# A change to a kernel

A Trainium2 kernel in raw Bass. Each change is traced through the code before it is run; then its result is given, and at the end why.

## The inputs

From the reference program:

~~~python
D_MODEL = 1024
BATCH = 1
SEQ = 2048
DEPTH = 2
DEC_BATCH = 1
DEC_SEQ = 32
PAST_LEN = 512
CHUNK = 64
EPS = 1e-6
H_A = 4
DK_A = 64
DV_A = 128
GATE_RANK_A = 16
GATE_NORM_A = 16.0
W_A = H_A * DV_A
H_B = 8
KVH_B = 2
G_B = H_B // KVH_B
HD_B = 64
W_B = H_B * HD_B
WINDOW = 128
WINDOW_CHUNKS = WINDOW // CHUNK
N_BUCKETS = 32
MAX_DISTANCE = 128
D_INNER_C = 2 * D_MODEL
P_C = 64
H_C = D_INNER_C // P_C
G_C = 4
HPG_C = H_C // G_C
N_C = 128
CONV_W = 4
CONV_DIM = D_INNER_C + 2 * G_C * N_C
N_AB = (DEPTH + 1) // 2
N_CL = DEPTH // 2
SPLIT_AB = (H_A * DK_A, H_A * DK_A, W_A, GATE_RANK_A, W_A, W_B, KVH_B * HD_B, KVH_B * HD_B, W_B)
D_IN_AB = 2 * H_A * DK_A + 2 * W_A + GATE_RANK_A + 2 * W_B + 2 * KVH_B * HD_B
SPLIT_C = (D_INNER_C, CONV_DIM, H_C)
D_IN_C = D_INNER_C + CONV_DIM + H_C
kernel_name = 'hybrid_gla_swa_ssd_stream_step'
F32 = jnp.float32
_drawn_inputs = setup_inputs
def setup_inputs(seed: int = 0) -> dict:
    key = jax.random.key(seed)
    ks = jax.random.split(key, 32)
    def nrm(i, shape, scale):
        return jax.random.normal(ks[i], shape, F32) * scale
    win_rows = min(WINDOW, PAST_LEN)
    dt0 = jnp.exp(jax.random.uniform(ks[20], (N_CL, H_C), F32) * (math.log(0.1) - math.log(0.001)) + math.log(0.001))
    dt_bias = dt0 + jnp.log(-jnp.expm1(-dt0))
    return {
        'x_prompt': nrm(0, (BATCH, SEQ, D_MODEL), 1.0),
        'x_sample': nrm(1, (DEC_BATCH, DEC_SEQ, D_MODEL), 1.0),
        'cache_swa_k': nrm(2, (N_AB, DEC_BATCH, win_rows, KVH_B, HD_B), 1.0),
        'cache_swa_v': nrm(3, (N_AB, DEC_BATCH, win_rows, KVH_B, HD_B), 1.0),
        'state_gla': nrm(4, (N_AB, DEC_BATCH, H_A, DK_A, DV_A), 0.5),
        'state_ssd': nrm(5, (N_CL, DEC_BATCH, H_C, P_C, N_C), 0.5),
        'state_conv': nrm(6, (N_CL, DEC_BATCH, CONV_W - 1, CONV_DIM), 1.0),
        'rms_g': 1.0 + nrm(7, (DEPTH, D_MODEL), 0.02),
        'w_in_ab': nrm(8, (N_AB, D_MODEL, D_IN_AB), D_MODEL ** -0.5),
        'w_gate_up_a': nrm(9, (N_AB, GATE_RANK_A, H_A * DK_A), GATE_RANK_A ** -0.5),
        'b_gate_a': nrm(10, (N_AB, H_A * DK_A), 0.1),
        'g_out_a': 1.0 + nrm(11, (N_AB, DV_A), 0.02),
        'g_q_b': 1.0 + nrm(12, (N_AB, HD_B), 0.02),
        'g_k_b': 1.0 + nrm(13, (N_AB, HD_B), 0.02),
        'sink_b': nrm(14, (N_AB, H_B), 0.5),
        'rel_bias': nrm(15, (N_BUCKETS, H_B), 0.5),
        'w_out_ab': nrm(16, (N_AB, W_A + W_B, D_MODEL), (W_A + W_B) ** -0.5),
        'w_in_c': nrm(17, (N_CL, D_MODEL, D_IN_C), D_MODEL ** -0.5),
        'conv_w_c': nrm(18, (N_CL, CONV_W, CONV_DIM), CONV_W ** -0.5),
        'conv_b_c': nrm(19, (N_CL, CONV_DIM), 0.02),
        'dt_bias_c': dt_bias,
        'a_log_c': jnp.log(jax.random.uniform(ks[21], (N_CL, H_C), F32, 1.0, 16.0)),
        'd_skip_c': 1.0 + nrm(22, (N_CL, H_C), 0.1),
        'g_y_c': 1.0 + nrm(23, (N_CL, D_INNER_C), 0.02),
        'w_out_c': nrm(24, (N_CL, D_INNER_C, D_MODEL), D_INNER_C ** -0.5),
    }
def setup_inputs(seed=0):
    import zlib
    import numpy as np
    out = dict(_drawn_inputs(seed))
    spreads = {}
    factors = {'g_out_a': 4.422, 'g_q_b': 8.0, 'g_k_b': 2.836, 'sink_b': 8.0, 'g_y_c': 4.055}
    for name, (base, spread) in spreads.items():
        noise = np.random.default_rng([zlib.crc32(name.encode()), seed]).standard_normal(out[name].shape)
        drawn = base * np.exp(spread * noise) if base else spread * noise
        out[name] = jnp.asarray(drawn.astype(out[name].dtype))
    for name, factor in factors.items():
        out[name] = (out[name] * factor).astype(out[name].dtype)
    return out
~~~

## The kernel

This version passes the check below. Parts that the changes do not touch are left out, as marked.

~~~python
from contextlib import ExitStack
import numpy as np
import concourse.bass as bass
from concourse import mybir
ALU = mybir.AluOpType
ACT = mybir.ActivationFunctionType
AX = mybir.AxisListType
F32 = mybir.dt.float32
U32 = mybir.dt.uint32
P = 128
DM = 1024
KT = DM // P
SEQ, DEC = 2048, 32
NT = 1 + SEQ // P
EPS = 1e-6
HA, DK, DV, RANK = 4, 64, 128, 16
HB, KVH, HD = 8, 2, 64
NBUCK, WIN = 32, 128
GC, HPG, PC, NC, HC = 4, 8, 64, 128, 32
DI = 2048
GW = DI // GC
CONV = DI + 2 * GC * NC
CT = CONV // P
# ... lines 24 to 40 left out
V_RMS0, V_RMS1, V_BG, V_GO, V_GQ, V_CB, V_GY = 0, 8, 16, 18, 19, 20, 44
V_ROWS = 60
def names(nc, phase, text):
    return {n: nc.alloc_semaphore(f"{phase}_{n}") for n in text.split()}
# ... lines 45 to 47 left out
class Chain:
    def __init__(self, eng, sem):
        self.eng, self.sem, self.base, self.k = eng, sem, 0, 0
    def tile(self, t):
        if not isinstance(t, int) or t > 0:
            if not hasattr(self, "per"):
                self.per = self.k
            self.base = t * self.per
        self.k = 0
# ... lines 57 to 60 left out
def prev(eng, sem, t, n=1):
    if not isinstance(t, int) or t > 0:
        eng.wait_ge(sem, n * t)
def bc(ap, n):
    a, b = ap.shape
    return ap.unsqueeze(2).to_broadcast([a, b, n])
def program(nc, a, o):
    ctx = ExitStack()
    with ctx:
        psum = [ctx.enter_context(nc.psum_tensor(f"bank{i}", [P, 512], F32)) for i in range(8)]
        def sb(name, shape, stack=ctx):
            return stack.enter_context(nc.sbuf_tensor(name, shape, F32))
        c = {}
        c["ident"] = sb("ident", [P, P])
        c["causal"] = sb("causal", [P, P])
        c["vec"] = sb("vec", [P, V_ROWS])
        c["convw"] = sb("convw", [P, TAPS * CT])
        c["convs"] = sb("convs", [P, 3 * CT])
# ... lines 79 to 81 left out
        c["dskip"] = sb("dskip", [P, HC])
# ... lines 83 to 88 left out
        d["hT"] = nc.dram_tensor("h1T", [NT, P, KT * P], F32).ap()
        d["dtok"] = nc.dram_tensor("dtok", [NT, P, 2 * HC], F32).ap()
        d["acT"] = nc.dram_tensor("acT", [NT, HC, P], F32).ap()
        d["yT"] = nc.dram_tensor("yT", [NT, P, DI // P, P], F32).ap()
# ... lines 93 to 100 left out
def setup(nc, a, c, d, w, psum):
    with ExitStack() as ctx:
        def sb(name, shape):
            return ctx.enter_context(nc.sbuf_tensor(name, shape, F32))
        rows = sb("rows", [V_ROWS, P])
# ... lines 106 to 118 left out
        def _(sp):
            r128 = "(r p) -> r p"
            for dst, src in (
# ... lines 122 to 139 left out
                (c["ident"][:, :], a["c_ident"]),
                (c["causal"][:, :], a["c_causal"]),
                (c["ones"][:, :], a["c_ones"]),
            ):
                sp.dma_start(dst, src).then_inc(s["params_in"], 16)
# ... lines 145 to 151 left out
        def _(dve):
            dve.wait_ge(s["params_in"], 16 * n_in)
            nc.vector.tensor_copy(trep[:, :, :], bc(table[:, :], P)).then_inc(s["table_spread"], 1)
            for h in range(HB):
                dve.wait_ge(s["offsets_full"], h + 1)
                nc.vector.tensor_copy(frep[:, h, :], psum[h][:, 0:REL]).then_inc(s["offsets_copied"], 1)
# ... lines 158 to 163 stand in the diff
            nc.vector.tensor_tensor(w["bias"][:, :, :], w["bias"][:, :, :],
                                    band[:, :].unsqueeze(1).to_broadcast([P, HB, 2 * P]), ALU.add).then_inc(s["set_dve"], 1)
            dve.wait_ge(s["set_dve"], 1)
            nc.vector.tensor_copy(w["bprev"][:, :, :], w["bias"][:, :, 0:P])
            dve.wait_ge(s["cols_copied"], 1)
            nc.vector.tensor_scalar(c["vec"][:, V_GQ:V_GQ + 1], c["vec"][:, V_GQ:V_GQ + 1], HD ** -0.5, None, ALU.mult)
        @block.scalar
        def _(act):
            act.wait_ge(s["params_in"], 16 * n_in)
            nc.scalar.activation(c["acol"][:, :], alog[:, :], ACT.Exp).then_inc(s["exp_a"], 1)
        @block.tensor
        def _(pe):
# ... lines 176 to 179 left out
            for k, (src, n) in enumerate(((rows, V_ROWS), (wrows, TAPS * CT), (srows, 3 * CT))):
                pe.wait_ge(s["offsets_copied"], k + 1)
                nc.tensor.transpose(psum[k][:, 0:n], src[:, :], c["ident"][0:n, 0:n]).then_inc(s["cols_full"], 1)
    return s
def layer_ab(nc, a, o, c, d, w, psum, ctx):
    def sb(name, shape):
        return ctx.enter_context(nc.sbuf_tensor(name, shape, F32))
# ... lines 187 to 193 left out
    hT = sb("hT", [P, KT, P])
# ... lines 195 to 219 left out
    st = sb("st", [P, 64])
    st2 = sb("st2", [P, 64])
    st3 = sb("st3", [P, 32])
    S = [sb("S_sample", [P, 2, DV]), sb("S_prompt", [P, 2, DV])]
# ... lines 224 to 226 left out
    dtok = sb("dtok_t", [P, 2 * HC])
    with ExitStack() as stack:
# ... lines 229 to 248 left out
        def rows(t):
            return DEC if is_sample(t) else P
        def steps(eng, start, step, end):
            start()
            step(0, True)
            with eng.Fori(1, NT - 2) as t:
                step(t, True)
            step(NT - 2, False)
            end()
# ... lines 258 to 295 left out
            def step(t, more):
                if more:
                    load_x(t + 2, xp[t + 1])
                residual(t, a["x_sample"][0] if is_sample(t) else xp[t - 1])
                stores(t)
            def end():
                step(NT - 1, False)
# ... lines 303 to 320 left out
                pool.sem_inc(s["pool_step"], 1)
                nc.gpsimd.tensor_copy(kz[:, :, :, 0:P], kz[:, :, :, P:2 * P]).then_inc(s["kv_shifted"], 1)
                pool.wait_ge(s["sc_added"], 4 * t + 4)
                pool.sem_inc(s["pool_step"], 1)
# ... lines 325 to 329 left out
                pool.sem_inc(s["pool_step"], 1)
# ... lines 331 to 335 left out
        def _(act):
# ... lines 337 to 378 left out
            def softmax(t):
# ... lines 380 to 383 left out
                for h in range(HB):
                    ins = A(sc[0:R, h, 0:nk], sc[0:R, h, 0:nk], ACT.Exp, bias=st2[0:R, 8 + h:9 + h],
                            accum_out=st2[0:R, 16 + h:17 + h])
# ... lines 387 to 400 left out
            def norm_x1(t):
                R = rows(t)
                cn.tile(t)
# ... lines 404 to 414 left out
            def time_step(t):
# ... lines 416 to 421 left out
                A(dtw[:, 1, 0:R], dtw[:, 1, 0:R], ACT.Ln, bias=1.0).then_inc(s["dt_ln"], 1)
            def q_squares(t):
                R = rows(t)
                act.wait_ge(s["qb_full"], t + 1)
                A(qn[0:R, :], B_QB[0:R, :], ACT.Square).then_inc(s["qb_sq"], 1)
            def window_in(t):
# ... lines 428 to 430 left out
                A(sqk[0:R, :], B_KV[0:R, 0:P], ACT.Square).then_inc(s["kv_sq"], 1)
# ... lines 432 to 434 left out
                A(vcur[0:R, :], B_KV[0:R, P:2 * P], ACT.Copy).then_inc(s["v_copied"], 1)
                act.wait_ge(s["qb_var"], t + 1)
                cq(A(st[0:R, 34:44], st[0:R, 24:34], ACT.Ln))
                A(st[0:R, 44:54], st[0:R, 34:44], ACT.Exp, scale=-0.5).then_inc(s["qb_ln"], 1)
                act.wait_ge(s["zb_full"], t + 1)
                A(zb[0:R, :], B_ZB[0:R, :], ACT.Exp, scale=-1.0).then_inc(s["zb_exp"], 1)
            def gla_core(t):
# ... lines 442 to 444 left out
                A(kd[0:R, :, :], B_KD[0:R, 0:2 * P].rearrange("p (j k) -> p j k", j=2), ACT.Copy).then_inc(s["kd_copied"], 1)
                act.wait_ge(s["o_full"], t + 1)
                for h in range(HA):
                    ins = A(sc[0:R, 0, 0:DV], B_O[0:R, h * DV:(h + 1) * DV], ACT.Square, accum_out=st[0:R, 8 + h:9 + h])
# ... lines 449 to 452 left out
                co(A(st[0:R, 16:20], st[0:R, 12:16], ACT.Ln))
                A(st[0:R, 20:24], st[0:R, 16:20], ACT.Exp, scale=-0.5).then_inc(s["o_ln"], 1)
                act.wait_ge(s["ktr_full"], t + 1)
                kp = B_KT[:, 0:KVH * P].rearrange("p (j r) -> p j r", j=KVH)
# ... lines 457 to 462 stand in the diff
                A(kz[HD:P, :, 1, 0:P], psum[7][HD:P, 0:KVH * P].rearrange("p (j r) -> p j r", j=KVH), ACT.Copy).then_inc(s["kcache_kept"], 1)
                norm_x(0)
                gate_low(0)
                gla_in(0)
# ... lines 467 to 470 left out
            def step(t, more):
# ... lines 472 to 482 left out
            def end():
                softmax(NT - 1)
                window_out(NT - 1)
                norm_x1(NT - 1)
                time_step(NT - 1)
            steps(act, start, step, end)
        @block.vector
        def _(dve):
            V = nc.vector
            cx, cg, cz, co, cq, ck, cb, cm, cd, cn, cdt = (Chain(dve, x) for x in (
# ... lines 493 to 563 left out
            def window_out(t):
# ... lines 565 to 577 left out
                for half in range(2):
                    dve.wait_ge(s["pv_full"], 2 * t + half + 1)
                    zh = zb[0:R, 256 * half:256 * half + 256].rearrange("p (h v) -> p h v", h=4)
# ... lines 581 to 705 left out
            def end():
                scores(NT - 1)
                turned_oa(NT - 1)
                window_out(NT - 1)
                norm_x1(NT - 1)
                turned_x1(NT - 1)
                time_step(NT - 1)
                time_step_tok(NT - 1)
            steps(dve, start, step, end)
        @block.tensor
        def _(pe):
# ... lines 717 to 811 left out
            def gate(t):
                prev(pe, s["x1_made"], t)
                project(B_ZB, 512, ZB, rows(t), s["zb_full"])
            def cores(t):
# ... lines 816 to 855 left out
                for pr in range(4):
# ... lines 857 to 861 left out
                    M(out[:, :, 0:nk], qT[:, pr, 0:R], kz[:, pr // 2, :, 0:nk], start=True, stop=True).then_inc(s["sc_full"], 1)
# ... lines 863 to 866 left out
            def start():
# ... lines 868 to 878 left out
                gate(0)
                turn_x(1)
                cores(0)
            def step(t, more):
# ... lines 883 to 888 left out
                gate(t + 1)
# ... lines 890 to 892 left out
            def end():
                window_out(NT - 1)
                layer1_in(NT - 1)
                time_step(NT - 1)
            steps(pe, start, step, end)
    return s
def layer_c(nc, a, o, c, d, psum):
    with ExitStack() as ctx:
# ... lines 901 to 912 stand in the diff
        bt = sb("b_tok", [P, P])
# ... lines 914 to 919 stand in the diff
        yT = sb("yT_t", [P, 4, P])
        ST = sb("ST", [P, GW])
        s0 = sb("s0", [P, 4, NC])
        srow = sb("srow", [P, 4, NC])
# ... lines 924 to 973 stand in the diff
            def first_state(g):
# ... lines 975 to 1013 stand in the diff
                        copy(c["tails"][:, 0, :, ct:ct + hi - lo].rearrange("p j c -> p c j"), ub[:, lo:hi, R:R + 3])
# ... lines 1015 to 1203 stand in the diff
        def sb(name, shape):
            return ctx.enter_context(nc.sbuf_tensor(name, shape, F32))
        w = sb("wout_c", [P, DI // P, DM])
        yT = [sb(f"yT_in{i}", [P, DI // P, P]) for i in range(2)]
        x1 = [sb(f"x1_in{i}", [P, DM]) for i in range(2)]
        tl = [sb(f"tail{i}", [3 * CT, P]) for i in range(2)]
# ... lines 1210 to 1216 left out
        def _(sp):
            wv = a["w_out_c"][0].rearrange("(k p) n -> p k n", p=P)
            def load(t, i, R=P):
                if not isinstance(t, int) or t > 1:
                    sp.wait_ge(sum_out[i], 8 * nth(t - 2, i))
                sp.dma_start(yT[i][:, :, 0:R], d["yT"][t][:, :, 0:R]).then_inc(y_in[i], 16)
                sp.dma_start(x1[i][0:R, :], d["x1"][t][0:R, :]).then_inc(y_in[i], 16)
            def store(t, i, dst, R=P):
                sp.wait_ge(s["sum_made"], 2 * t + 2)
                sp.dma_start(dst, x1[i][0:R, :]).then_inc(sum_out[i], 16)
# ... lines 1227 to 1245 left out
        def over_tiles(eng, tile):
            tile(0, 0, DEC)
            with eng.Fori(1, NT, 2) as t:
                tile(t, 1, P)
                tile(t + 1, 0, P)
# ... lines 1251 to 1255 left out
            def tile(t, i, R):
                dve.wait_ge(y_in[i], 16 * nth(t, i))
                for n in range(2):
                    dve.wait_ge(s["sum_full"], 2 * t + n + 1)
                    nc.vector.tensor_tensor(x1[i][0:R, 512 * n:512 * n + 512], x1[i][0:R, 512 * n:512 * n + 512],
                                            psum[2 * i + n][0:R, :], ALU.add).then_inc(s["sum_made"], 1)
# ... lines 1262 to 1267 left out
            def tile(t, i, R):
                pe.wait_ge(y_in[i], 16 * nth(t, i))
                if not isinstance(t, int) or t > 1:
                    pe.wait_ge(s["sum_made"], 2 * t - 2)
                for n in range(2):
                    for k in range(DI // P):
                        ins = nc.tensor.matmul(psum[2 * i + n][0:R, :], yT[i][:, k, 0:R], w[:, k, 512 * n:512 * n + 512],
                                               start=(k == 0), stop=(k == DI // P - 1))
                    ins.then_inc(s["sum_full"], 1)
# ... lines 1277 to 1285 left out
def constants():
    q, k = np.arange(P), np.arange(2 * P)
    n = 2 * P - 1 - np.arange(REL)
    half, exact = NBUCK // 2, NBUCK // 4
# ... lines 1290 to 1308 left out
    ins = {n: nc.dram_tensor(f"in_{n}", v.shape, F32, kind="ExternalInput").ap() for n, v in arrays.items()}
# ... lines 1310 to 1313 left out
~~~

## The check

Each version is built for the chip and then run in the instruction-level simulator with its race detector on. The run must end, and the outputs must be finite and agree with the reference within bounds. A version can fail by a data race, a semaphore race, a deadlock, NaN or inf, wrong values, a read of memory that it has not written, or a refusal by the build. The simulator fills memory that was never written with NaN and refuses most reads of bytes that still belong to an earlier tile.

## Change 1, to the kernel above

~~~diff
--- before.py
+++ after.py
@@ -158,6 +158,9 @@
             for k, (dst, n) in enumerate(((c["vec"], V_ROWS), (c["convw"], TAPS * CT), (c["convs"], 3 * CT))):
                 dve.wait_ge(s["cols_full"], k + 1)
                 nc.vector.tensor_copy(dst[:, :], psum[k][:, 0:n]).then_inc(s["cols_copied"], 1)
+            dve.wait_ge(s["cols_copied"], 3)
+            nc.vector.tensor_scalar(c["convw"][:, :], c["convw"][:, :], 0.5, None, ALU.mult)
+            nc.vector.tensor_scalar(c["vec"][:, V_CB:V_CB + CT], c["vec"][:, V_CB:V_CB + CT], 0.5, None, ALU.mult)
             dve.wait_ge(s["exp_a"], 1)
             nc.vector.tensor_scalar(c["acol"][:, :], c["acol"][:, :], -1.0, None, ALU.mult)
             dve.wait_ge(s["bias_in"], 16)
@@ -457,6 +460,7 @@
                 A(kz[0:HD, :, 0, P:P + R], kp[0:HD, :, 0:R], ACT.Copy)
                 A(kz[HD:P, :, 1, P:P + R], kp[HD:P, :, 0:R], ACT.Copy).then_inc(s["kz_made"], 1)
             def start():
+                act.preload_act_table_set("natural_log_exp_and_others")
                 act.wait_ge(s["init0"], 5)
                 act.wait_ge(s["kcache_full"], 1)
                 A(kz[0:HD, :, 0, 0:P], psum[7][0:HD, 0:KVH * P].rearrange("p (j r) -> p j r", j=KVH), ACT.Copy)
@@ -901,12 +905,12 @@
         def sb(name, shape):
             return ctx.enter_context(nc.sbuf_tensor(name, shape, F32))
         wg = [sb(f"w_group{i}", [P, KT, CG]) for i in range(2)]
-        hT = sb("hT_c", [P, KT, P])
+        hT = [sb(f"hT_c{i}", [P, KT, P]) for i in range(2)]
         acb = sb("acb", [P, HPG, P])
         dtk = sb("dtk", [P, 2 * HPG])
         ub = sb("u", [P, 6, 3 + P])
         acc = sb("conv_acc", [P, 6, P])
-        sig = sb("conv_sig", [P, 6, P])
+        th = sb("conv_tanh", [P, 6, P])
         ed = sb("ed", [P, HPG, P])
         mt = sb("mt", [P, HPG, P])
         cbm = sb("cbm", [P, P])
@@ -914,6 +918,8 @@
         xdt = sb("xdt", [P, GW])
         xw = sb("xw", [P, GW])
         xd = sb("xd", [P, GW])
+        zh = sb("z_half", [P, GW])
+        zt = sb("z_tanh", [P, GW])
         zs = sb("zs", [P, GW])
         yb = sb("yb", [P, GW])
         yn = sb("yn", [P, GW])
@@ -924,50 +930,62 @@
         eac = sb("eac", [P, HPG])
         eal = sb("eal", [P, HPG])
         st = sb("st_c", [P, 8])
-        s = names(nc, "c", """w_in0 w_in1 h_in ac_in s0_in act_chain dve_chain pool_chain pool_step tail_set
-            xbc_full u_made conv0_made conv_made sig_exp xc_made z_full z_exp
-            ed_made e_made xtr_full btr_full bt_made cb_full cbm_made m_made xdt_made xw_made eac_made
-            inter_full intra_full intra_used sup_full st_new
+        s = names(nc, "c", """w_in0 w_in1 h_in0 h_in1 ac_in s0_in act_norm dve_conv dve_y dve_w dve_norm pool_chain pool_step tail_set
+            xbc0_full xbc1_full u0_made u1_made conv0_made conv_made x_tanh xc_made z_full z_taken zs_made
+            ed_made e_made xtr_full btr_full bt_made cb_full cbm_made m_made xdt_made xd_made xw_made eac_made
+            inter_full inter_used intra_full intra_used sup_full st_new
             yb_made y_sq y_var y_ln y_rstd yn_made ytr_full yT_made y_out
             s0_full exp_full srow_made state_out""")
         block = ctx.enter_context(nc.Block())
-        def rows(t):
-            return DEC if isinstance(t, int) and t == 0 else P
-        def st_before(g, t):
-            return 19 * g + (1 if isinstance(t, int) and t == 0 else t + 2)
-        def over_tiles(eng, tile, before=None, between=None, after=None):
+        (B_X, B_BC, B_Z, B_YT, B_XT, B_CB, B_INTER, B_INTRA, B_SUP, B_STATE) = (
+            psum[0], psum[1], psum[2], psum[3], psum[4], psum[5], psum[6], (psum[7], psum[5]), psum[4], psum[3])
+        class Unit:
+            def __init__(self, g, t, odd=0):
+                self.g, self.t, self.u = g, t, NT * g + t
+                self.sample = isinstance(t, int) and t == 0
+                self.last = isinstance(t, int) and t == NT - 1
+                self.R = DEC if self.sample else P
+                self.buf = (g + (t if isinstance(t, int) else odd)) % 2
+                self.st_before = 19 * g + (1 if self.sample else t + 2)
+                self.nth2 = self.u + 2 - self.buf
+        def done(eng, sem, x, n=1):
+            if x is not None:
+                eng.wait_ge(sem, n * (x.u + 1))
+        def steps(eng, start, step, end):
+            start(Unit(0, 0))
             for g in range(GC):
-                if before:
-                    before(g)
-                tile(g, 0)
-                if between:
-                    between(g)
-                with eng.Fori(1, NT) as t:
-                    tile(g, t)
-                if after:
-                    after(g)
+                step(Unit(g, 0), Unit(g, 1), Unit(g - 1, NT - 1) if g else None)
+                step(Unit(g, 1), Unit(g, 2), Unit(g, 0))
+                with eng.Fori(2, NT - 3, 2) as t:
+                    for i in range(2):
+                        step(Unit(g, t + i, i), Unit(g, t + i + 1, i + 1), Unit(g, t + i - 1, i + 1))
+                for t in range(NT - 3, NT - 1):
+                    step(Unit(g, t), Unit(g, t + 1), Unit(g, t - 1))
+                step(Unit(g, NT - 1), Unit(g + 1, 0) if g + 1 < GC else None, Unit(g, NT - 2))
+            end(Unit(GC - 1, NT - 1))
         @block.sync
         def _(sp):
             def weights(g):
                 wv = a["w_in_c"][0].rearrange("(k p) n -> p k n", p=P)
                 if g >= 2:
                     sp.wait_ge(s["z_full"], NT * (g - 1))
+                    sp.wait_ge(s["xbc1_full"], NT * (g - 1))
                 for dst, src, n in ((0, ZC + g * GW, GW), (GW, XC + g * GW, GW), (2 * GW, BC + g * NC, NC), (2 * GW + NC, CC + g * NC, NC)):
                     sp.dma_start(wg[g % 2][:, :, dst:dst + n], wv[:, :, src:src + n]).then_inc(
                         (s["w_in0"], s["w_in1"])[g % 2], 16)
-            def load(g, t):
-                R, u = rows(t), NT * g + t
-                prev(sp, s["z_full"], u)
-                sp.dma_start(hT[:, :, 0:R], d["hT"][t].rearrange("p (k r) -> p k r", k=KT)[:, :, 0:R]).then_inc(s["h_in"], 16)
-                prev(sp, s["ed_made"], u)
-                prev(sp, s["eac_made"], u)
-                prev(sp, s["xdt_made"], u)
-                sp.dma_start(acb[:, :, 0:R], d["acT"][t][g * HPG:(g + 1) * HPG, 0:R].partition_broadcast(P)).then_inc(s["ac_in"], 16)
-                sp.dma_start(dtk[0:R, :], d["dtok"][t][0:R, 2 * HPG * g:2 * HPG * (g + 1)]).then_inc(s["ac_in"], 16)
-            def store(g, t):
-                R, u = rows(t), NT * g + t
-                sp.wait_ge(s["yT_made"], u + 1)
-                sp.dma_start(d["yT"][t][:, 4 * g:4 * g + 4, 0:R], yT[:, :, 0:R]).then_inc(s["y_out"], 16)
+            def load_h(x, before):
+                done(sp, s["xbc1_full"], before)
+                sp.dma_start(hT[x.buf][:, :, 0:x.R], d["hT"][x.t].rearrange("p (k r) -> p k r", k=KT)[:, :, 0:x.R]).then_inc(
+                    (s["h_in0"], s["h_in1"])[x.buf], 16)
+            def load_ac(x, before):
+                done(sp, s["ed_made"], before)
+                done(sp, s["eac_made"], before)
+                done(sp, s["xdt_made"], before)
+                sp.dma_start(acb[:, :, 0:x.R], d["acT"][x.t][x.g * HPG:(x.g + 1) * HPG, 0:x.R].partition_broadcast(P)).then_inc(s["ac_in"], 16)
+                sp.dma_start(dtk[0:x.R, :], d["dtok"][x.t][0:x.R, 2 * HPG * x.g:2 * HPG * (x.g + 1)]).then_inc(s["ac_in"], 16)
+            def store(x):
+                done(sp, s["yT_made"], x)
+                sp.dma_start(d["yT"][x.t][:, 4 * x.g:4 * x.g + 4, 0:x.R], yT[:, :, 0:x.R]).then_inc(s["y_out"], 16)
             def state(g, k, dst):
                 sp.wait_ge(s["srow_made"], 2 * g + k + 1)
                 sp.dma_start(dst[0, 0, g * HPG:(g + 1) * HPG].rearrange("(q h) p n -> (h p) q n", h=2), srow[:, :, :]).then_inc(s["state_out"], 16)
@@ -975,39 +993,40 @@
                 if g:
                     sp.wait_ge(s["s0_full"], g)
                 sp.dma_start(s0[:, :, :], a["state_ssd"][0, 0, g * HPG:(g + 1) * HPG].rearrange("(q h) p n -> (h p) q n", h=2)).then_inc(s["s0_in"], 16)
-            first_state(0)
-            load(0, 0)
-            weights(0)
-            weights(1)
-            for g in range(GC):
-                load(g, 1)
-                store(g, 0)
-                state(g, 0, o["ssd_sample"])
-                with sp.Fori(1, NT - 1) as t:
-                    load(g, t + 1)
-                    store(g, t)
-                if g + 1 < GC:
-                    first_state(g + 1)
-                    load(g + 1, 0)
-                store(g, NT - 1)
-                state(g, 1, o["ssd_prompt"])
-                if g + 2 < GC:
-                    weights(g + 2)
+            def start(first):
+                first_state(0)
+                load_h(first, None)
+                load_ac(first, None)
+                weights(0)
+                load_h(Unit(0, 1), None)
+                weights(1)
+            def step(cur, nxt, prv):
+                if nxt is not None and not nxt.last:
+                    load_h(Unit(nxt.g, nxt.t + 1, 1 - nxt.buf + nxt.g), cur)
+                elif nxt is not None and nxt.g + 1 < GC:
+                    load_h(Unit(nxt.g + 1, 0), cur)
+                if prv is not None:
+                    store(prv)
+                if nxt is not None:
+                    load_ac(nxt, cur)
+                if cur.sample:
+                    state(cur.g, 0, o["ssd_sample"])
+                    if cur.g + 1 < GC:
+                        first_state(cur.g + 1)
+                if cur.last:
+                    state(cur.g, 1, o["ssd_prompt"])
+                    if cur.g + 2 < GC:
+                        weights(cur.g + 2)
+            steps(sp, start, step, store)
             sp.wait_ge(s["y_out"], 16 * GC * NT)
             sp.wait_ge(s["state_out"], 32 * GC)
         @block.gpsimd
         def _(pool):
-            link = Chain(pool, s["pool_chain"])
             copy = nc.gpsimd.tensor_copy
             parts = lambda g: ((0, 4, 4 * g), (4, 5, 16 + g), (5, 6, 20 + g))
-            def before(g):
-                for lo, hi, ct in parts(g):
-                    src = c["convs"][:, :].rearrange("p (j c) -> p c j", j=3)[:, ct:ct + hi - lo, :]
-                    ins = copy(ub[:, lo:hi, 0:3], src)
-                ins.then_inc(s["tail_set"], 1)
             def tile(g, t):
-                R, u = rows(t), NT * g + t
-                pool.wait_ge(s["conv_made"], u + 1)
+                R = DEC if isinstance(t, int) else P
+                pool.wait_ge(s["conv_made"], NT * g + t + 1)
                 pool.sem_inc(s["pool_step"], 1)
                 if isinstance(t, int):
                     for lo, hi, ct in parts(g):
@@ -1015,189 +1034,281 @@
                     nc.gpsimd.memset(ub[:, :, 0:3], 0.0).then_inc(s["tail_set"], 1)
                 else:
                     copy(ub[:, :, 0:3], ub[:, :, R:R + 3]).then_inc(s["tail_set"], 1)
-            def after(g):
+            for g in range(GC):
+                for lo, hi, ct in parts(g):
+                    src = c["convs"][:, :].rearrange("p (j c) -> p c j", j=3)[:, ct:ct + hi - lo, :]
+                    ins = copy(ub[:, lo:hi, 0:3], src)
+                ins.then_inc(s["tail_set"], 1)
+                tile(g, 0)
+                with pool.Fori(1, NT) as t:
+                    tile(g, t)
                 pool.wait_ge(s["tail_set"], 18 * (g + 1))
                 for lo, hi, ct in parts(g):
                     ins = copy(c["tails"][:, 1, :, ct:ct + hi - lo].rearrange("p j c -> p c j"), ub[:, lo:hi, 0:3])
                 ins.then_inc(s["pool_chain"], 1)
                 pool.wait_ge(s["pool_chain"], g + 1)
-            over_tiles(pool, tile, before, None, after)
         @block.scalar
         def _(act):
-            link = Chain(act, s["act_chain"])
+            link = Chain(act, s["act_norm"])
             A = nc.scalar.activation
-            def tile(g, t):
-                R, u = rows(t), NT * g + t
-                link.tile(u)
-                act.wait_ge(s["ac_in"], 32 * u + 32)
-                prev(act, s["yb_made"], u)
-                A(eac[0:R, :], dtk[0:R, HPG:2 * HPG], ACT.Exp)
-                A(eal[:, :], acb[:, :, R - 1], ACT.Exp).then_inc(s["eac_made"], 1)
-                act.wait_ge(s["tail_set"], 18 * g + t + 1)
-                act.wait_ge(s["xbc_full"], 2 * u + 1)
-                A(ub[:, 0:4, 3:3 + R], psum[0][:, :].rearrange("p (j r) -> p j r", j=4)[:, :, 0:R], ACT.Copy)
-                act.wait_ge(s["xbc_full"], 2 * u + 2)
-                A(ub[:, 4:6, 3:3 + R], psum[1][:, 0:2 * P].rearrange("p (j r) -> p j r", j=2)[:, :, 0:R], ACT.Copy).then_inc(s["u_made"], 1)
-                act.wait_ge(s["u_made"], u + 1)
-                prev(act, s["sup_full"], u)
+            def gate(x, before):
+                done(act, s["z_full"], x)
+                done(act, s["zs_made"], before)
+                A(zt[0:x.R, :], B_Z[0:x.R, :], ACT.Tanh, scale=0.5)
+                A(zh[0:x.R, :], B_Z[0:x.R, :], ACT.Copy, scale=0.5).then_inc(s["z_taken"], 1)
+            def channels(x):
+                R = x.R
+                act.wait_ge(s["tail_set"], 18 * x.g + x.t + 1)
+                done(act, s["xbc0_full"], x)
+                A(ub[:, 0:4, 3:3 + R], B_X[:, :].rearrange("p (j r) -> p j r", j=4)[:, :, 0:R], ACT.Copy).then_inc(s["u0_made"], 1)
+                done(act, s["xbc1_full"], x)
+                A(ub[:, 4:6, 3:3 + R], B_BC[:, 0:2 * P].rearrange("p (j r) -> p j r", j=2)[:, :, 0:R], ACT.Copy).then_inc(s["u1_made"], 1)
+            def norm_sum(x):
+                done(act, s["yb_made"], x)
+                A(yn[0:x.R, :], yb[0:x.R, :], ACT.Square, accum_out=st[0:x.R, 0:1]).then_inc(s["y_sq"], 1)
+            def norm(x):
+                R = x.R
+                link.tile(x.u)
+                done(act, s["y_var"], x)
+                link(A(st[0:R, 2:3], st[0:R, 1:2], ACT.Ln))
+                A(st[0:R, 3:4], st[0:R, 2:3], ACT.Exp, scale=-0.5).then_inc(s["y_ln"], 1)
+                done(act, s["y_rstd"], x)
+                A(yn[0:R, :], yb[0:R, :], ACT.Copy, scale=st[0:R, 5:6]).then_inc(s["yn_made"], 1)
+            def start(first):
+                gate(first, None)
+                channels(first)
+            def step(cur, nxt, prv):
+                R, g = cur.R, cur.g
+                done(act, s["u0_made"], cur)
+                done(act, s["u1_made"], cur)
+                done(act, s["inter_full"], prv)
                 for i in range(6):
                     ct = (4 * g + i, 16 + g, 20 + g)[max(0, i - 3)]
                     ins = A(acc[:, i, 0:R], ub[:, i, 3:3 + R], ACT.Identity, scale=c["convw"][:, 3 * CT + ct:3 * CT + ct + 1],
                             bias=c["vec"][:, V_CB + ct:V_CB + ct + 1])
                 ins.then_inc(s["conv0_made"], 1)
-                act.wait_ge(s["ed_made"], u + 1)
-                prev(act, s["intra_full"], u)
+                act.wait_ge(s["st_new"], cur.st_before)
+                done(act, s["ac_in"], cur, 32)
+                A(eac[0:R, :], dtk[0:R, HPG:2 * HPG], ACT.Exp)
+                A(eal[:, :], acb[:, :, R - 1], ACT.Exp).then_inc(s["eac_made"], 1)
+                done(act, s["ed_made"], cur)
                 A(ed[0:R, :, 0:R], ed[0:R, :, 0:R], ACT.Exp).then_inc(s["e_made"], 1)
-                act.wait_ge(s["conv_made"], u + 1)
-                A(sig[:, :, 0:R], acc[:, :, 0:R], ACT.Exp, scale=-1.0).then_inc(s["sig_exp"], 1)
-                act.wait_ge(s["z_full"], u + 1)
-                A(zs[0:R, :], psum[2][0:R, :], ACT.Exp, scale=-1.0).then_inc(s["z_exp"], 1)
-                act.wait_ge(s["btr_full"], u + 1)
-                A(bt[0:R, :], psum[4][0:R, 0:P], ACT.Copy).then_inc(s["bt_made"], 1)
-                act.wait_ge(s["yb_made"], u + 1)
-                A(yn[0:R, :], yb[0:R, :], ACT.Square, accum_out=st[0:R, 0:1]).then_inc(s["y_sq"], 1)
-                act.wait_ge(s["y_var"], u + 1)
-                link(A(st[0:R, 2:3], st[0:R, 1:2], ACT.Ln))
-                A(st[0:R, 3:4], st[0:R, 2:3], ACT.Exp, scale=-0.5).then_inc(s["y_ln"], 1)
-                act.wait_ge(s["y_rstd"], u + 1)
-                A(yn[0:R, :], yb[0:R, :], ACT.Copy, scale=st[0:R, 5:6]).then_inc(s["yn_made"], 1)
-            over_tiles(act, tile)
+                if prv is not None:
+                    norm_sum(prv)
+                done(act, s["conv_made"], cur)
+                A(th[:, :, 0:R], acc[:, :, 0:R], ACT.Tanh).then_inc(s["x_tanh"], 1)
+                if prv is not None:
+                    norm(prv)
+                if nxt is not None:
+                    gate(nxt, cur)
+                    channels(nxt)
+            def end(last):
+                norm_sum(last)
+                norm(last)
+            steps(act, start, step, end)
         @block.vector
         def _(dve):
-            link = Chain(dve, s["dve_chain"])
+            cv, cy, cw, cn = Chain(dve, s["dve_conv"]), Chain(dve, s["dve_y"]), Chain(dve, s["dve_w"]), Chain(dve, s["dve_norm"])
             V = nc.vector
             heads = lambda ap: ap.rearrange("p (h e) -> p h e", h=HPG)
-            def before(g):
+            def first_state(g):
                 dve.wait_ge(s["s0_full"], g + 1)
-                V.tensor_copy(ST[:, :], psum[3][:, :]).then_inc(s["st_new"], 1)
+                V.tensor_copy(ST[:, :], B_STATE[:, :]).then_inc(s["st_new"], 1)
             def export(g, k):
                 dve.wait_ge(s["exp_full"], 2 * g + k + 1)
                 if g or k:
                     dve.wait_ge(s["state_out"], 16 * (2 * g + k))
-                V.tensor_copy(srow[:, :, :], psum[3][:, :].rearrange("p (q n) -> p q n", q=4)).then_inc(s["srow_made"], 1)
-            def between(g):
-                export(g, 0)
-                V.memset(ST[:, :], 0.0).then_inc(s["st_new"], 1)
-            def tile(g, t):
-                R, u = rows(t), NT * g + t
-                link.tile(u)
-                dve.wait_ge(s["ac_in"], 32 * u + 32)
+                V.tensor_copy(srow[:, :, :], B_STATE[:, :].rearrange("p (q n) -> p q n", q=4)).then_inc(s["srow_made"], 1)
+            def decays(x):
+                R = x.R
+                done(dve, s["ac_in"], x, 32)
                 for h in range(HPG):
                     ins = V.tensor_scalar(ed[0:R, h, 0:R], acb[0:R, h, 0:R], dtk[0:R, HPG + h:HPG + h + 1], 0.0,
                                           ALU.subtract, ALU.min)
                 ins.then_inc(s["ed_made"], 1)
-                dve.wait_ge(s["conv0_made"], u + 1)
+            def conv(x):
+                R, g = x.R, x.g
+                cv.tile(x.u)
+                done(dve, s["conv0_made"], x)
                 for tap in (2, 1, 0):
                     for i in range(6):
                         ct = (4 * g + i, 16 + g, 20 + g)[max(0, i - 3)]
                         ins = V.scalar_tensor_tensor(acc[:, i, 0:R], ub[:, i, tap:tap + R], c["convw"][:, tap * CT + ct:tap * CT + ct + 1],
                                                      acc[:, i, 0:R], ALU.mult, ALU.add)
                     if tap:
-                        link(ins)
+                        cv(ins)
                 ins.then_inc(s["conv_made"], 1)
-                dve.wait_ge(s["sig_exp"], u + 1)
-                link(V.tensor_scalar(sig[:, :, 0:R], sig[:, :, 0:R], 1.0, None, ALU.add))
-                link(V.reciprocal(sig[:, :, 0:R], sig[:, :, 0:R]))
-                V.tensor_tensor(acc[:, :, 0:R], acc[:, :, 0:R], sig[:, :, 0:R], ALU.mult).then_inc(s["xc_made"], 1)
-                dve.wait_ge(s["z_exp"], u + 1)
-                link(V.tensor_scalar(zs[0:R, :], zs[0:R, :], 1.0, None, ALU.add))
-                link(V.reciprocal(zs[0:R, :], zs[0:R, :]))
-                V.tensor_tensor(zs[0:R, :], psum[2][0:R, :], zs[0:R, :], ALU.mult)
-                dve.wait_ge(s["xtr_full"], u + 1)
-                V.tensor_tensor(heads(xdt[0:R, :]), heads(psum[3][0:R, :]), bc(dtk[0:R, 0:HPG], PC), ALU.mult).then_inc(s["xdt_made"], 1)
-                V.tensor_tensor(heads(xd[0:R, :]), heads(psum[3][0:R, :]), bc(c["dskip"][0:R, g * HPG:(g + 1) * HPG], PC), ALU.mult)
-                dve.wait_ge(s["e_made"], u + 1)
-                dve.wait_ge(s["xdt_made"], u + 1)
-                V.tensor_tensor(heads(xw[0:R, :]), heads(xdt[0:R, :]), bc(ed[0:R, :, R - 1], PC), ALU.mult).then_inc(s["xw_made"], 1)
-                dve.wait_ge(s["cb_full"], u + 1)
-                V.tensor_tensor(cbm[0:R, 0:R], psum[5][0:R, 0:R], c["causal"][0:R, 0:R], ALU.mult).then_inc(s["cbm_made"], 1)
-                dve.wait_ge(s["cbm_made"], u + 1)
-                V.tensor_tensor(mt[0:R, :, 0:R], ed[0:R, :, 0:R], cbm[0:R, 0:R].unsqueeze(1).to_broadcast([R, HPG, R]),
-                                ALU.mult).then_inc(s["m_made"], 1)
-                dve.wait_ge(s["eac_made"], u + 1)
-                dve.wait_ge(s["inter_full"], u + 1)
-                link(V.tensor_tensor(heads(yb[0:R, :]), heads(psum[6][0:R, :]), bc(eac[0:R, :], PC), ALU.mult))
-                link(V.tensor_tensor(yb[0:R, :], yb[0:R, :], xd[0:R, :], ALU.add))
-                dve.wait_ge(s["st_new"], st_before(g, t))
-                link(V.tensor_tensor(heads(ST[:, :]), heads(ST[:, :]), bc(eal[:, :], PC), ALU.mult))
-                dve.wait_ge(s["sup_full"], u + 1)
-                V.tensor_tensor(ST[:, :], ST[:, :], psum[1][:, :], ALU.add).then_inc(s["st_new"], 1)
+            def heads_sum(x):
+                R = x.R
+                cy.tile(x.u)
                 for half in range(2):
-                    dve.wait_ge(s["intra_full"], 2 * u + half + 1)
+                    dve.wait_ge(s["intra_full"], 2 * x.u + half + 1)
                     yv = yb[0:R, 256 * half:256 * half + 256].rearrange("p (q e c) -> p q e c", q=2, e=2)
-                    iv = psum[(7, 0)[half]][0:R, :].rearrange("p (q f e c) -> p q f e c", q=2, f=2, e=2)
+                    iv = B_INTRA[half][0:R, :].rearrange("p (q f e c) -> p q f e c", q=2, f=2, e=2)
                     for e in range(2):
                         ins = V.tensor_tensor(yv[:, :, e, :], yv[:, :, e, :], iv[:, :, e, e, :], ALU.add)
                 ins.then_inc(s["intra_used"], 1)
-                dve.wait_ge(s["intra_used"], u + 1)
+                done(dve, s["intra_used"], x)
                 V.tensor_tensor(yb[0:R, :], yb[0:R, :], zs[0:R, :], ALU.mult).then_inc(s["yb_made"], 1)
-                dve.wait_ge(s["y_sq"], u + 1)
-                V.tensor_scalar(st[0:R, 1:2], st[0:R, 0:1], 1.0 / GW, EPS, ALU.mult, ALU.add).then_inc(s["y_var"], 1)
-                dve.wait_ge(s["y_ln"], u + 1)
-                link(V.scalar_tensor_tensor(st[0:R, 4:5], st[0:R, 3:4], -0.5, st[0:R, 3:4], ALU.mult, ALU.mult))
-                link(V.tensor_tensor(st[0:R, 4:5], st[0:R, 4:5], st[0:R, 1:2], ALU.mult))
+            def norm(x):
+                R = x.R
+                cn.tile(x.u)
+                done(dve, s["y_ln"], x)
+                cn(V.scalar_tensor_tensor(st[0:R, 4:5], st[0:R, 3:4], -0.5, st[0:R, 3:4], ALU.mult, ALU.mult))
+                cn(V.tensor_tensor(st[0:R, 4:5], st[0:R, 4:5], st[0:R, 1:2], ALU.mult))
                 V.scalar_tensor_tensor(st[0:R, 5:6], st[0:R, 4:5], 1.5, st[0:R, 3:4], ALU.add, ALU.mult).then_inc(s["y_rstd"], 1)
-                dve.wait_ge(s["ytr_full"], u + 1)
-                prev(dve, s["y_out"], u, 16)
-                V.tensor_tensor(yT[:, :, 0:R], psum[3][:, :].rearrange("p (k r) -> p k r", k=4)[:, :, 0:R],
+            def variance(x):
+                done(dve, s["y_sq"], x)
+                V.tensor_scalar(st[0:x.R, 1:2], st[0:x.R, 0:1], 1.0 / GW, EPS, ALU.mult, ALU.add).then_inc(s["y_var"], 1)
+            def turned(x, before):
+                R, g = x.R, x.g
+                done(dve, s["ytr_full"], x)
+                done(dve, s["y_out"], before, 16)
+                V.tensor_tensor(yT[:, :, 0:R], B_YT[:, :].rearrange("p (k r) -> p k r", k=4)[:, :, 0:R],
                                 bc(c["vec"][:, V_GY + 4 * g:V_GY + 4 * g + 4], R), ALU.mult).then_inc(s["yT_made"], 1)
-            over_tiles(dve, tile, before, between, lambda g: export(g, 1))
+            def scan(x, before):
+                R, g = x.R, x.g
+                cw.tile(x.u)
+                done(dve, s["xtr_full"], x)
+                V.tensor_tensor(heads(xdt[0:R, :]), heads(B_XT[0:R, :]), bc(dtk[0:R, 0:HPG], PC), ALU.mult).then_inc(s["xdt_made"], 1)
+                done(dve, s["btr_full"], x)
+                V.tensor_copy(bt[0:R, :], B_CB[0:R, 0:P]).then_inc(s["bt_made"], 1)
+                done(dve, s["cb_full"], x)
+                V.tensor_tensor(cbm[0:R, 0:R], B_CB[0:R, P:P + R], c["causal"][0:R, 0:R], ALU.mult).then_inc(s["cbm_made"], 1)
+                done(dve, s["e_made"], x)
+                done(dve, s["cbm_made"], x)
+                V.tensor_tensor(mt[0:R, :, 0:R], ed[0:R, :, 0:R], cbm[0:R, 0:R].unsqueeze(1).to_broadcast([R, HPG, R]),
+                                ALU.mult).then_inc(s["m_made"], 1)
+                done(dve, s["xdt_made"], x)
+                V.tensor_tensor(heads(xw[0:R, :]), heads(xdt[0:R, :]), bc(ed[0:R, :, R - 1], PC), ALU.mult).then_inc(s["xw_made"], 1)
+                V.tensor_tensor(heads(xd[0:R, :]), heads(B_XT[0:R, :]), bc(c["dskip"][0:R, g * HPG:(g + 1) * HPG], PC), ALU.mult).then_inc(s["xd_made"], 1)
+                done(dve, s["inter_full"], x)
+                done(dve, s["eac_made"], x)
+                done(dve, s["yn_made"], before)
+                V.tensor_tensor(heads(yb[0:R, :]), heads(B_INTER[0:R, :]), bc(eac[0:R, :], PC), ALU.mult).then_inc(s["inter_used"], 1)
+                dve.wait_ge(s["st_new"], x.st_before)
+                cw(V.tensor_tensor(heads(ST[:, :]), heads(ST[:, :]), bc(eal[:, :], PC), ALU.mult))
+                done(dve, s["inter_used"], x)
+                done(dve, s["xd_made"], x)
+                cw(V.tensor_tensor(yb[0:R, :], yb[0:R, :], xd[0:R, :], ALU.add))
+                done(dve, s["sup_full"], x)
+                V.tensor_tensor(ST[:, :], ST[:, :], B_SUP[:, :], ALU.add).then_inc(s["st_new"], 1)
+            def start(first):
+                first_state(0)
+            def step(cur, nxt, prv):
+                R = cur.R
+                decays(cur)
+                conv(cur)
+                if prv is not None:
+                    heads_sum(prv)
+                done(dve, s["z_taken"], cur)
+                V.scalar_tensor_tensor(zs[0:R, :], zt[0:R, :], 1.0, zh[0:R, :], ALU.add, ALU.mult).then_inc(s["zs_made"], 1)
+                if prv is not None:
+                    variance(prv)
+                done(dve, s["x_tanh"], cur)
+                V.scalar_tensor_tensor(acc[:, :, 0:R], th[:, :, 0:R], 1.0, acc[:, :, 0:R], ALU.add, ALU.mult).then_inc(s["xc_made"], 1)
+                if prv is not None:
+                    norm(prv)
+                    turned(prv, two_before(prv))
+                scan(cur, prv)
+                if cur.sample:
+                    export(cur.g, 0)
+                    V.memset(ST[:, :], 0.0).then_inc(s["st_new"], 1)
+                if cur.last:
+                    export(cur.g, 1)
+                    if nxt is not None:
+                        first_state(nxt.g)
+            def two_before(x):
+                if isinstance(x.t, int) and x.u == 0:
+                    return None
+                return Unit(x.g - 1, NT - 1) if x.sample else Unit(x.g, x.t - 1)
+            def end(last):
+                heads_sum(last)
+                variance(last)
+                norm(last)
+                turned(last, two_before(last))
+            steps(dve, start, step, end)
         @block.tensor
         def _(pe):
             M, T = nc.tensor.matmul, nc.tensor.transpose
-            def before(g):
+            def first_state(g):
                 pe.wait_ge(s["s0_in"], 16 * g + 16)
                 if g:
                     pe.wait_ge(s["srow_made"], 2 * g)
                 for q in range(4):
-                    ins = T(psum[3][:, q * P:(q + 1) * P], s0[:, q, :], c["ident"][:, :])
+                    ins = T(B_STATE[:, q * P:(q + 1) * P], s0[:, q, :], c["ident"][:, :])
                 ins.then_inc(s["s0_full"], 1)
-            def export(g, k):
-                pe.wait_ge(s["st_new"], 19 * g + (2 if k == 0 else 19))
-                pe.wait_ge(s["yT_made"], NT * g + (1 if k == 0 else NT))
+            def export(x, before, k):
+                pe.wait_ge(s["st_new"], x.st_before + 1)
+                done(pe, s["yT_made"], before)
                 for q in range(4):
-                    ins = T(psum[3][:, q * P:(q + 1) * P], ST[:, q * P:(q + 1) * P], c["ident"][:, :])
+                    ins = T(B_STATE[:, q * P:(q + 1) * P], ST[:, q * P:(q + 1) * P], c["ident"][:, :])
                 ins.then_inc(s["exp_full"], 1)
-            def tile(g, t):
-                R, u = rows(t), NT * g + t
-                w = wg[g % 2]
-                if isinstance(t, int):
-                    pe.wait_ge((s["w_in0"], s["w_in1"])[g % 2], 64 * (g // 2 + 1))
-                pe.wait_ge(s["h_in"], 16 * u + 16)
-                prev(pe, s["intra_used"], u)
-                for j in range(6):
+            def gate(x, before):
+                if x.sample:
+                    pe.wait_ge((s["w_in0"], s["w_in1"])[x.g % 2], 64 * (x.g // 2 + 1))
+                pe.wait_ge((s["h_in0"], s["h_in1"])[x.buf], 8 * x.nth2)
+                done(pe, s["z_taken"], before)
+                for k in range(KT):
+                    ins = M(B_Z[0:x.R, :], hT[x.buf][:, k, 0:x.R], wg[x.g % 2][:, k, 0:GW], start=(k == 0), stop=(k == KT - 1))
+                ins.then_inc(s["z_full"], 1)
+            def channels(x, before, part):
+                done(pe, (s["u0_made"], s["u1_made"])[part], before)
+                for j in (range(4), range(4, 6))[part]:
+                    out = (B_X, B_BC)[part][:, (j % 4) * P:(j % 4) * P + x.R]
                     for k in range(KT):
-                        ins = M(psum[j // 4][:, (j % 4) * P:(j % 4) * P + R], w[:, k, GW + j * P:GW + (j + 1) * P], hT[:, k, 0:R],
+                        ins = M(out, wg[x.g % 2][:, k, GW + j * P:GW + (j + 1) * P], hT[x.buf][:, k, 0:x.R],
                                 start=(k == 0), stop=(k == KT - 1))
-                    if j in (3, 5):
-                        ins.then_inc(s["xbc_full"], 1)
-                for k in range(KT):
-                    ins = M(psum[2][0:R, :], hT[:, k, 0:R], w[:, k, 0:GW], start=(k == 0), stop=(k == KT - 1))
-                ins.then_inc(s["z_full"], 1)
-                pe.wait_ge(s["xc_made"], u + 1)
-                pe.wait_ge(s["st_new"], st_before(g, t))
-                prev(pe, s["yT_made"], u)
+                ins.then_inc((s["xbc0_full"], s["xbc1_full"])[part], 1)
+            def turned(x):
+                R = x.R
+                done(pe, s["yn_made"], x)
+                for k in range(4):
+                    ins = T(B_YT[:, k * P:k * P + R], yn[0:R, k * P:(k + 1) * P], c["ident"][0:R, 0:R])
+                ins.then_inc(s["ytr_full"], 1)
+            def start(first):
+                first_state(0)
+                gate(first, None)
+                channels(first, None, 0)
+                channels(first, None, 1)
+            def step(cur, nxt, prv):
+                R = cur.R
+                if nxt is not None:
+                    gate(nxt, cur)
+                    channels(nxt, cur, 0)
+                pe.wait_ge(s["st_new"], cur.st_before)
+                if prv is not None:
+                    turned(prv)
+                done(pe, s["xc_made"], cur)
                 for j in range(4):
-                    ins = T(psum[3][0:R, j * P:(j + 1) * P], acc[:, j, 0:R], c["ident"][:, :])
+                    ins = T(B_XT[0:R, j * P:(j + 1) * P], acc[:, j, 0:R], c["ident"][:, :])
                 ins.then_inc(s["xtr_full"], 1)
-                T(psum[4][0:R, 0:P], acc[:, 4, 0:R], c["ident"][:, :]).then_inc(s["btr_full"], 1)
-                M(psum[5][0:R, 0:R], acc[:, 4, 0:R], acc[:, 5, 0:R], start=True, stop=True).then_inc(s["cb_full"], 1)
-                M(psum[6][0:R, :], acc[:, 5, 0:R], ST[:, :], start=True, stop=True).then_inc(s["inter_full"], 1)
-                pe.wait_ge(s["bt_made"], u + 1)
-                pe.wait_ge(s["xw_made"], u + 1)
-                pe.wait_ge(s["u_made"], u + 1)
-                M(psum[1][:, :], bt[0:R, :], xw[0:R, :], start=True, stop=True).then_inc(s["sup_full"], 1)
-                pe.wait_ge(s["m_made"], u + 1)
+                done(pe, s["intra_used"], prv)
+                T(B_CB[0:R, 0:P], acc[:, 4, 0:R], c["ident"][:, :]).then_inc(s["btr_full"], 1)
+                M(B_CB[0:R, P:P + R], acc[:, 4, 0:R], acc[:, 5, 0:R], start=True, stop=True).then_inc(s["cb_full"], 1)
+                done(pe, s["inter_used"], prv)
+                M(B_INTER[0:R, :], acc[:, 5, 0:R], ST[:, :], start=True, stop=True).then_inc(s["inter_full"], 1)
+                if nxt is not None:
+                    channels(nxt, cur, 1)
+                done(pe, s["m_made"], cur)
                 for h in range(HPG):
-                    ins = M(psum[(7, 0)[h // 4]][0:R, (h % 4) * P:(h % 4 + 1) * P], mt[0:R, h, 0:R],
+                    ins = M(B_INTRA[h // 4][0:R, (h % 4) * P:(h % 4 + 1) * P], mt[0:R, h, 0:R],
                             xdt[0:R, (h // 2) * P:(h // 2 + 1) * P], start=True, stop=True)
                     if h % 4 == 3:
                         ins.then_inc(s["intra_full"], 1)
-                pe.wait_ge(s["yn_made"], u + 1)
-                for k in range(4):
-                    ins = T(psum[3][:, k * P:k * P + R], yn[0:R, k * P:(k + 1) * P], c["ident"][0:R, 0:R])
-                ins.then_inc(s["ytr_full"], 1)
-            over_tiles(pe, tile, before, lambda g: export(g, 0), lambda g: export(g, 1))
+                done(pe, s["xw_made"], cur)
+                done(pe, s["xd_made"], cur)
+                M(B_SUP[:, :], bt[0:R, :], xw[0:R, :], start=True, stop=True).then_inc(s["sup_full"], 1)
+                if cur.sample:
+                    export(cur, prv, 0)
+                if cur.last:
+                    export(cur, prv, 1)
+                    if nxt is not None:
+                        first_state(nxt.g)
+            def end(last):
+                pe.wait_ge(s["srow_made"], 2 * GC)
+                turned(last)
+            steps(pe, start, step, end)
     return s
 def project_c(nc, a, o, c, d, psum):
     with ExitStack() as ctx:
~~~

### Trace

1. Hunks in order.
- Setup DVE: waits `cols_copied` 3, halves `convw` and `vec[:, 20:44]`.
- `layer_ab` ACT `start`: adds `act.preload_act_table_set(...)`.
- `layer_c` buffers: `hT` doubled, `sig` renamed `th`, new `zh`, `zt`.
- Semaphores split; bank names X=0, BC=1, Z=2, YT=STATE=3, XT=SUP=4, CB=5, INTER=6, INTRA=(7,5); `Unit`, `done`, `steps`.
- SP: `load_h` two units ahead, `load_ac`, delayed `store`.
- Pool: loop inlined.
- ACT, DVE, PE: pipelined over cur/nxt/prv; SiLU through Tanh; `bt` copy moved to DVE.

2. Setup. The wait for 3 covers all three column copies. The existing scaling writes column 19, disjoint from 20:44. Arithmetic: `acc`=x/2, `(th+1)*acc` = x·sigmoid(x); `zt`=tanh(z/2), `zh`=z/2 gives the same form. On `preload_act_table_set` the Trainium skill does not say; the verdict cannot rest on it.

3. Space. Growth per partition: `hT` 4096 bytes, `zh` and `zt` 2048 each. The total needs left-out lines.

4. Loop and parity. NT=17: steps 0, 1, `Fori(2,14,2)` covering 2..13, then 14, 15, 16. With t even, cur has odd=i, nxt i+1, prv i+1: correct parities. buf=(g+t)%2 equals u%2 since 17 is odd. `8*nth2`: u=0 gives 16, u=1 gives 16, u=2 gives 32; one DMA per unit. In `load_h(Unit(nxt.g, nxt.t+1, 1-nxt.buf+nxt.g))`, buf=(2g+1-nxt.buf)%2, the other buffer. It overwrites the buffer of cur after `xbc1_full` of cur, the last PE group reading it, `gate` and part 0 being earlier matmuls; TensorE: Matmul & The Clock Gate in the Trainium skill states that matmuls complete in program order. That closes it. At t=15 nxt is last and (g+1,0) loads; at t=16 (g+1,1) loads.

5. Weights. `weights(2)` at cur=(0,16) waits `z_full` and `xbc1_full` ≥17, all of group 0. PE needs it at step (1,16). No cycle arises.

6. `st_new` per group: first_state 1, scan(sample) 2, memset 3, t=1 gives 4, t=16 gives 19. `st_before`: 1, then t+2; export waits 2 and 19. Consistent.

7. ACT `acc` write for cur against PE and DVE users in prv: `inter_full` of prv is the last PE reader and follows the `xc_made` wait. `th` write follows `conv_made` of cur, later than `xc_made` of prv through the same chain. Closed.

8. `eac`/`eal` write waits `st_new` ≥ cur.st_before, the final ST add of prv. Does that order the DVE read of `eac`? The `yb` multiply increments `inter_used`, and `done(dve, s["inter_used"], x)` precedes the add; `eal` read is chained by `cw`. For (g,1) the count is the memset, issued after waits that follow. Closed.

9. `ed` write in `decays(cur)` against prv readers. `mt` and `xw` read `ed` on DVE; PE waits `m_made`, `xw_made` before `sup_full`, which DVE waits in scan(prv). ACT's in-place Exp is covered by `e_made`. Closed. `acb`/`dtk` reload waits `ed_made`, `eac_made`, `xdt_made` of cur, which are all the readers.

10. `ub`. `channels(nxt)` writes columns 3:3+R after `tail_set` ≥18g+t+1, incremented after Pool's `conv_made` wait and tail copy. For (g+1,0): 18g+19 is the `convs` copy. Cur's conv needs `u0_made`, `u1_made`, waited by ACT. Closed as counted.

11. Bank 5. CB writes wait `intra_used` of prv. The `btr_full` transpose is followed at once by the `cb` matmul into B_CB columns 128:128+R. DVE runs `done(dve, s["btr_full"], x)` then `V.tensor_copy(bt[0:R, :], B_CB[0:R, 0:P])`. Is this read kept apart from the `cb` matmul in the same bank and partitions? The wait `done(dve, s["cb_full"], x)` comes only after the copy. Before it DVE waited `xtr_full`, `btr_full`, and `ytr_full` of prv, all earlier on PE than the `cb` matmul. PE does not wait `bt_made` before that matmul; the old `pe.wait_ge(s["bt_made"])` is gone, and formerly the two used banks 4 and 5. The PSUM page of the Trainium skill states that a TensorE write and a VectorE read on one bank and quadrant collide even on disjoint columns, and that guarding must be by bank. Nothing orders this pair; it first occurs at unit (0,0), partitions 0:32. In time the `xdt` multiply precedes the copy, so an overlap in cycles is unlikely, but no semaphore chain orders them.

12. Bank 5 further. INTRA[1] writes wait `m_made`, after `cbm_made` was waited by DVE. Is the `bt` copy finished then? It precedes `cbm` on DVE but its `bt_made` is waited by nobody. PE reads `bt` in the `sup` matmul after `xw_made`, `xd_made`, later DVE instructions. The order rests on later DVE increments implying earlier completion; a drain between DVE ops suggests so, and it remains a second exposure.

13. Bank 4. XT transposes for cur follow `pe.wait_ge(s["st_new"], cur.st_before)`, the add reading SUP. SUP waits `xd_made` and `xw_made` (after `xdt_made`). Closed.

14. Bank 3. `turned(prv)` on PE at step cur: the earlier reader is DVE `turned` of two before, issued ahead of scan(prv), whose `st_new` PE waits. After export at sample, the memset count (3) follows the `srow` copy in DVE order, without a wait on `srow_made`; this again depends on same-engine completion. The memset of ST follows `exp_full`. Export waits `yT_made` of prv. `first_state` waits `srow_made` ≥2g; the step then waits its `st_new`.

15. Banks 2, 0, 1, 6, 7. Z waits `z_taken`; X, BC wait `u0_made`, `u1_made` of cur; INTER waits `inter_used`. Bank 7 follows `intra_used` of prv. `zs` rewrite directly follows the `yb*zs` read on DVE with no wait, a same-engine write after read.

16. Deadlock test at a middle step. DVE: decays needs `ac_in` (SP issued it last step, after `store(prv)` needing `yT_made`, made before scan). conv needs ACT `conv0_made`, needing `inter_full` prv. ACT then waits `st_new` prv (done), `yb_made` prv (after conv), `conv_made`, `y_var`, `y_rstd`; DVE supplies `y_var`, waits `x_tanh` (issued before norm), then `y_ln`. PE `turned(prv)` waits `yn_made`, then `xc_made`. ACT `gate(nxt)` has `z_full`, `zs_made`; `channels(nxt)` waits `xbc1_full`, reached by PE after `inter`. DVE `turned` waits `y_out` of two before, stored in the prior SP step, which opens with `load_h` waiting `xbc1_full` already made. No cycle.

17. Weighing. Counts, parity and arithmetic hold and no hang appears. The unordered pair in bank 5, DVE's `bt` copy against PE's `cb` matmul, exists from the first unit; same-engine exposures come behind it. A build refusal of the preload call cannot be excluded, nor a detector that tolerates disjoint columns. The forecast is a data race by PSUM bank conflict.

Verdict before the run: it fails with a data race (chance of passing: 30 in 100).

### Result

The version failed with a data race.

~~~text
PsumBankConflict: PSUM bank conflict (core 0): DVE READ(bank5) and the earlier PE WRITE(bank5) both use PSUM bank 5, partitions 0-31, and nothing orders them: the earlier instruction is PE instruction #3349 and engine DVE is only synchronized with PE instructions through #3348.
Prior Instruction I-6600 :  PE Matmult out=[dt.float32@bank5_set+128:[[512, 32], [1, 32]]] in=[dt.float32@conv_acc_set+640:[[768, 128], [1, 32]], dt.float32@conv_acc_set+512:[[768, 128], [1, 32]]] start_tensor_calc=True stop_tensor_calc=True tile_size=(128, 32) tile_position=(0, 0)  update:S[c_cb_full]++1
Current Instruction I-4131 : DVE TensorCopy wait:S[c_btr_full]>=1 out=[dt.float32@b_tok_set:[[128, 32], [1, 128]]] in=[dt.float32@bank5_set:[[512, 32], [1, 128]]]  update:S[c_bt_made]++1
~~~

## Trying a fix

Step 11 found it: PE #3348 is the `btr_full` transpose, #3349 the `cb_full` matmul at bank 5 offset 128, and the DVE reader is the `bt` copy at unit (0,0). Its read must wait `cb_full`; that keeps the new bank layout.

~~~diff
--- before.py
+++ after.py
@@ -1173,6 +1173,6 @@
                 V.tensor_tensor(heads(xdt[0:R, :]), heads(B_XT[0:R, :]), bc(dtk[0:R, 0:HPG], PC), ALU.mult).then_inc(s["xdt_made"], 1)
                 done(dve, s["btr_full"], x)
+                done(dve, s["cb_full"], x)
                 V.tensor_copy(bt[0:R, :], B_CB[0:R, 0:P]).then_inc(s["bt_made"], 1)
-                done(dve, s["cb_full"], x)
                 V.tensor_tensor(cbm[0:R, 0:R], B_CB[0:R, P:P + R], c["causal"][0:R, 0:R], ALU.mult).then_inc(s["cbm_made"], 1)
                 done(dve, s["e_made"], x)
~~~

After `cb_full`, PE writes bank 5 again only past `m_made`, whose DVE instruction follows both reads of the bank. The wait adds no cycle, since the matmul follows the transpose with no wait between. Counts and space stay. The main risk is a hidden fault later on: `bt_made` is waited by nobody, so PE's read of `bt` rests on `xw_made` and `xd_made` from later DVE instructions. Banks 3 and 4 recount as ordered. Chance of passing: 86 in 100.

The patched version failed with a data race.

~~~text
RaceCondition: Single-core race (core 0)
WRITE(zs) without proper synchronization with prior op READ(zs) which is DVE instruction #1399, but this WRITE is only synchronized with DVE instructions through #1398.
Prior Instruction I-4192 : DVE TensorTensor wait:S[c_intra_used]>=1 out=[dt.float32@yb_set:[[512, 32], [1, 512]]] in=[dt.float32@yb_set:[[512, 32], [1, 512]], dt.float32@zs_set:[[512, 32], [1, 512]]] op=AluOpType.mult  update:S[c_yb_made]++1
Current Instruction I-4194 : DVE TensorScalarPtr wait:S[c_z_taken]>=2 out=[dt.float32@zs_set:[[512, 128], [1, 512]]] in=[dt.float32@z_tanh_set:[[512, 128], [1, 512]], 1, dt.float32@z_half_set:[[512, 128], [1, 512]]] op0=AluOpType.add reverse0=False op1=AluOpType.mult reverse1=False apply_transpose=False is_tensor_scalar_addr=False is_scalar_tensor_tensor=True is_tensor_tensor_scan=False negate_second_output=False  update:S[c_zs_made]++1
~~~

### A second try, on top of the first

The bank 5 conflict is gone; the first cause was right, and a fault it hid now shows. Step 15 named it. At step (0,1), `heads_sum(prv)` ends in the multiply `yb*zs`, DVE #1399, which reads `zs` and increments `yb_made`. The write of `zs` for cur follows at once and waits only `z_taken` 2. DVE is synchronized with itself through #1398, the last half-sum, by `intra_used`; ACT's path to `z_taken` holds no later DVE instruction. The delayed `heads_sum(prv)` placed directly before the new `zs` line set it off. This repair makes the write wait for that read. `yb_made` is its own increment, so waiting prv's count before the write suffices. The rewrites of `ed`, `cbm`, `mt`, `xd`, `yb` and `st` are already covered by `sup_full`, `yn_made` or chains.

~~~diff
--- before.py
+++ after.py
@@ -1202,4 +1202,5 @@
                 if prv is not None:
                     heads_sum(prv)
+                    done(dve, s["yb_made"], prv)
                 done(dve, s["z_taken"], cur)
                 V.scalar_tensor_tensor(zs[0:R, :], zt[0:R, :], 1.0, zh[0:R, :], ALU.add, ALU.mult).then_inc(s["zs_made"], 1)
~~~

`yb_made` reaches prv's u+1 exactly with the multiply that reads `zs`, so the write is ordered after it at every unit; unit (0,0) has no earlier reader. DVE waits for its own earlier instruction, so no cycle arises, and no count or space changes. Recounting the remaining reuse of buffers and banks found each ordered. What remains is a hidden fault past unit 1, at a group change or export, or a wrong value from the Tanh form. Chance of passing: 82 in 100.

The patched version passed the check.

The pass confirms both orders: the `bt` copy after `cb_full`, and the `zs` rewrite after prv's `yb_made`. It does not show behaviour on a chip, where the patched version was not run. The patch cures both faults and keeps the pipeline. It gives up the `bt` copy beside the `cb` matmul, and a `zs` rewrite started before the multiply has completed. The first try says that the read must wait `cb_full`; that is one of two places. PE could instead wait `bt_made` before the `cb` matmul, which puts its write after the read; this was not run.

## Why change 1 failed

The bank rule comes from the message and from the Trainium skill, "PSUM — Partial Sum Buffer": two engines on one bank and quadrant collide even on disjoint columns. Before the change the two PE outputs had `psum[4]` and `psum[5]`.

The second rule comes from the second message: queue order on DVE does not by itself order a write after an earlier read there. Before the change ACT waited for the previous unit's `yb_made` before it rewrote `zs`, and DVE then waited `z_exp`.

On a chip (not run) an overlap in bank 5 would raise `PSUM_COLLISION` and can corrupt the values read; whether the two overlap depends on timing.

The trace in hindsight. The forecast was right, and step 11 decided it.

Steps 8 and 13 misname the awaited count at the group edges. They call `cur.st_before` the final `ST` add of prv, but at (g,0) with g ≥ 1 it is the `first_state` copy, and at (g,1) it is the memset, which step 8 does note. The order still holds there, since PE's `export` waits for the count of the add before either is made.

The first run settles step 17's doubts: the preload call builds, and the detector does not tolerate disjoint columns. The second run shows that step 15's `zs` rewrite fails by itself once bank 5 is ordered. Step 15 says that the `zs` rewrite follows the read with no wait; a wait on `z_taken` stands between them, but it does not cover that read. The exposures of step 12 (`bt_made` unwaited) and step 14 (memset after the `srow` copy) remain in the patched version, so the check accepts them: there another engine waits for a later DVE increment. The pass also closes the space total that step 3 left open. Step 11's remark on an unlikely overlap was a guess.

To carry over. When a change packs two PE outputs into one PSUM bank, check that each DVE or ACT read of that bank is ordered, before or after, against every PE write into the same bank and quadrant, not only against the write whose columns it reads. When a change moves a buffer's rewrite to the engine that reads the buffer, check that some wait, direct or through another engine, or an explicit drain orders the rewrite after the last read.
